# A change to a kernel

A Trainium2 kernel in raw Bass. Each change is traced through the code before it is run; then its result is given, and at the end why.

## The inputs

From the reference program:

~~~python
D_MODEL = 1024
BATCH = 1
SEQ = 256
DEPTH = 1
GLA_HEADS = 4
GLA_DK = D_MODEL // 8
GLA_DV = D_MODEL // 4
GLA_LOWRANK = 16
GLA_GATE_NORM = 16.0
GLA_CHUNK = 64
MOBA_HEADS = 8
MOBA_HD = D_MODEL // 8
MOBA_BLOCK = 256
MOBA_TOPK = 3
MOBA_Q_CHUNK = 16
ROPE_THETA = 500000.0
ROPE_DIM = MOBA_HD // 4
PEER_HEADS = 8
PEER_NKEYS = 128
PEER_N_EXPERTS = PEER_NKEYS * PEER_NKEYS
PEER_DKEY = 256
PEER_TOPK = 16
PEER_TOKEN_CHUNK = 128
DEEPNORM_ALPHA = (2.0 * DEPTH) ** 0.25
DEEPNORM_BETA = (8.0 * DEPTH) ** -0.25
LN_EPS = 1e-5
RMS_EPS = 1e-6
NEG_INF = -1e30
GLA_QK_W = GLA_HEADS * GLA_DK
GLA_V_W = GLA_HEADS * GLA_DV
MOBA_W = MOBA_HEADS * MOBA_HD
IN_SPLITS = (GLA_QK_W, GLA_QK_W, GLA_V_W, GLA_V_W, GLA_LOWRANK, MOBA_W, MOBA_W, MOBA_W, D_MODEL, D_MODEL)
IN_IS_VALUE = (False, False, True, False, False, False, False, True, False, False)
IN_WIDTH = sum(IN_SPLITS)
IN_SPLIT_POINTS = tuple(int(v) for v in np.cumsum(IN_SPLITS)[:-1])
def setup_inputs(seed: int = 0) -> dict:
    key = jax.random.key(seed)
    ks = jax.random.split(key, 16)
    f32 = jnp.float32
    def nrm(k, shape, s):
        return jax.random.normal(k, shape, f32) * s
    col_scale = jnp.concatenate([jnp.full((w,), DEEPNORM_BETA if is_v else 1.0, f32)
                                 for w, is_v in zip(IN_SPLITS, IN_IS_VALUE)])
    return {
        "x": nrm(ks[0], (BATCH, SEQ, D_MODEL), 1.0),
        "w_in": nrm(ks[1], (DEPTH, D_MODEL, IN_WIDTH), D_MODEL ** -0.5) * col_scale,
        "gla_w_decay": nrm(ks[2], (DEPTH, GLA_LOWRANK, GLA_QK_W), GLA_LOWRANK ** -0.5),
        "gla_b_decay": nrm(ks[3], (DEPTH, GLA_QK_W), 0.1),
        "gla_norm_g": 1.0 + nrm(ks[4], (DEPTH, GLA_DV), 0.02),
        "w_out": nrm(ks[5], (DEPTH, D_MODEL, D_MODEL), D_MODEL ** -0.5 * DEEPNORM_BETA),
        "ln1_g": 1.0 + nrm(ks[6], (DEPTH, D_MODEL), 0.02),
        "ln1_b": nrm(ks[7], (DEPTH, D_MODEL), 0.02),
        "peer_w_q": nrm(ks[8], (DEPTH, D_MODEL, PEER_HEADS * PEER_DKEY), D_MODEL ** -0.5),
        "peer_sub_keys": nrm(ks[9], (DEPTH, 2, PEER_NKEYS, PEER_DKEY // 2), (PEER_DKEY // 2) ** -0.5),
        "peer_u": nrm(ks[10], (DEPTH, PEER_N_EXPERTS, D_MODEL), D_MODEL ** -0.5),
        "peer_v": nrm(ks[11], (DEPTH, PEER_N_EXPERTS, D_MODEL), DEEPNORM_BETA),
        "ln2_g": 1.0 + nrm(ks[12], (DEPTH, D_MODEL), 0.02),
        "ln2_b": nrm(ks[13], (DEPTH, D_MODEL), 0.02),
    }
def setup_inputs(seed=0):
    import zlib
    import numpy as np
    out = dict(_drawn_inputs(seed))
    spreads = {}
    factors = {'gla_norm_g': 3.701, 'ln2_g': 2.89, 'ln2_b': 2.747}
    for name, (base, spread) in spreads.items():
        noise = np.random.default_rng([zlib.crc32(name.encode()), seed]).standard_normal(out[name].shape)
        drawn = base * np.exp(spread * noise) if base else spread * noise
        out[name] = __import__('jax').numpy.asarray(drawn.astype(out[name].dtype))
    for name, factor in factors.items():
        out[name] = (out[name] * factor).astype(out[name].dtype)
    return out
~~~

## The kernel

This version passes the check below. Parts that the changes do not touch are left out, as marked.

~~~python
import numpy as np
import concourse.bass as bass
from concourse import mybir
from concourse.alu_op_type import AluOpType as ALU
F32 = mybir.dt.float32
F32R = mybir.dt.float32r
BF16 = mybir.dt.bfloat16
U32 = mybir.dt.uint32
ACT = mybir.ActivationFunctionType
AX = mybir.AxisListType
P = 128
SEQ, D = 256, 1024
NT = SEQ // P
KC = D // P
W = 1024
NS = 4
AHEAD = NS - 1
GH, GDK, GDV, GLR, GC = 4, D // 8, D // 4, 16, 64
NCH = SEQ // GC
GATE_NORM = 16.0
MH, HD = 8, D // 8
HALF = HD // 8
THETA = 500000.0
PH, NK, TOPK = 8, 128, 16
ALPHA = 2.0 ** 0.25
LN_EPS, RMS_EPS, NEG = 1e-5, 1e-6, -1e30
LOWEST = -3.0e38
CW = 512
ORDER = (("q_b", 1024), ("k_b", 1024), ("v_b", 1024), ("q_a", 512), ("k_a", 512),
         ("v_a", 1024), ("r_a", 1024), ("gate_b", 1024), ("gate_a", 1024))
WIDTH_IN = (("q_a", 512), ("k_a", 512), ("v_a", 1024), ("r_a", 1024), ("lr", 16), ("q_b", 1024),
            ("k_b", 1024), ("v_b", 1024), ("gate_a", 1024), ("gate_b", 1024))
AT = {}
# ... lines 34 to 37 left out
PW = _o
NCHUNK = PW // CW
TILES_IN = NCHUNK * 4
TILES_OUT = D // P
TILES_Q = PH * 2
TILES_U = NK
TILES_V = NK
T_OUT = TILES_IN
T_Q = T_OUT + TILES_OUT
T_U = T_Q + TILES_Q
T_V = T_U + TILES_U
T_END = T_V + TILES_V
DVE_COLS = 3 * W // 4
LOOPED = 6
HEADS = 4 * LOOPED
HEAD_STEPS = dict(transposes=0, qk_copy=1, scores=2, maxima=3, exp=4, probs=5, probs_copy=6,
                  output=7, normalize=8)
GLA_TP, GLA_QK, GLA_WITHIN, GLA_COPIES = 47, (48, 49), 51, 52
SILU, TIMES_NORM = 49, (51, 52)
GLA_DS, GLA_STATE, GLA_OUT, GLA_SSQ, GLA_VAR = (53, 54, 55), (54, 55, 56), (56, 57), (57, 58), (58, 59)
GLA_SQRT, GLA_RMS = (59, 60), (60, 61)
GATE_B, TIMES_GATE_B, GATE_A, Y_HALF = 56, (57, 58), 60, 61
TAIL = 3
Y_LATE = 2
BLK = 4
HOTS = 2
RING = (0, 1)
SEL_BANKS = (6, 7)
VB = (0, 1, 6, 7)
NTMP = 2
CHUNKS = SEQ // BLK
HALF_CHUNKS = CHUNKS // NT
ONE_PER_TWO, ONE_PER_TILE = 28, 92
SEL_AT = (23, 83)
EXP_AT = (20, 79)
def after(c):
    if c < HALF_CHUNKS:
        return ONE_PER_TWO + 2 * c + 1
    return ONE_PER_TILE + c - HALF_CHUNKS
CHUNK_AFTER = {after(c): c for c in range(CHUNKS)}
FIRST_LATE = after(0) + 1
H_DONE = after(CHUNKS - 1) + 2
def late_tokens(u):
    return BLK * sum(after(c) < u for c in range(CHUNKS))
def routing_steps(t, u):
    if t == 0:
        return 2 - u % 2
    return int(u % 8 != 7)
class Tile:
    def __init__(self, first, i=None, per=0):
        self.first, self.i, self.per = first, i, per
        self.slot = first % NS
    def plus(self, n):
        return Tile(self.first + n, self.i, self.per)
    def number(self, add=0):
        return self.first + add if self.i is None else self.i * self.per + (self.first + add)
    def round(self, times=1, add=0):
        r = self.first // NS * times + add
        return r if self.i is None else self.i * (self.per // NS * times) + r
class Chain:
    def __init__(self, eng, sem, spare):
        self.eng, self.sem, self.spare = eng, sem, spare
        self.n, self.i, self.per = 0, None, 0
    def enter(self, i, per):
        self.i, self.per, self.start = i, per, self.n
    def leave(self, times):
        assert self.n - self.start == self.per, (self.n - self.start, self.per)
        self.n = self.start + times * self.per
        self.i = None
    def step(self, ins):
        ins.then_inc(self.sem, 1)
        self.n += 1
    def wait(self):
        if self.i is None:
            self.eng.wait_ge(self.sem, self.n)
        else:
            hold(self.eng, self.sem, self.i * self.per + self.n, self.spare)
    def do(self, ins):
        self.step(ins)
        self.wait()
def head_at(step, m):
    h, odd = divmod(m - HEADS - HEAD_STEPS[step], 2)
    return h if not odd and 0 <= h < MH else None
def hold(eng, sem, value, spare):
    eng.wait_ge(sem, value)
    eng.sem_inc(spare, 1)
def layer(nc, x, xT, w_lr, w_tiles_in, w_tiles_out, w_tiles_q, w_tiles_u, w_tiles_v, w_decay,
# ... lines 125 to 127 left out
    def place(name, shape, dt=F32, alias=None):
        size = int(np.prod(shape[1:])) * (2 if dt is BF16 else 4)
        offset = at[0] if alias is None else alias
        t = nc.alloc_sbuf_tensor_at(name, shape, dt, offset=offset)
        if alias is None:
            at[0] += (size + 31) // 32 * 32
        return t
# ... lines 135 to 141 left out
    xt = place("xt", [P, NT, D])
# ... lines 143 to 145 left out
    stats = place("stats", [P, NT, 2, 6])
    mv = place("mv", [P, NT, 2])
# ... lines 148 to 184 left out
    H = place("H", [P, NK, SEQ])
# ... lines 186 to 209 left out
    hhi = place("hhi", [P, NS, SEQ], F32R, alias=hot_at)
    hlo = place("hlo", [P, NS, SEQ], F32R, alias=hot_at + NS * SEQ * 4)
    g2b = place("g2b", [P, D], alias=act_at)
    b2b = place("b2b", [P, D], alias=act_at + D * 4)
    ps = nc.alloc_psum_tensor("ps", [P, 8, CW], F32)
    HID = (2, 3, 4, 5)
    Y_BANKS = (4, 5, 2, 3)
    DS_BANKS = ((4, 5), (6, 7), (4, 5))
    OUTB = (6, 7, 0, 1)
    names = ("raw_full0 raw_full1 raw_full2 raw_full3 in_xT0 in_xT1 in_xT2 in_xT3 in_lr in_x in_small "
             "in_ln1 in_ln2 hi_ready lo_ready_dve lo_ready_pool tiles_used evac_act evac_dve consts "
             "act_split_hi act_split_lo lr_done lr_copied z_done z_read roped mo_tp mo_qk mo_s mo_max "
             "mo_exp mo_pt mo_ptc mo_o mo_out gl_l gl_sum gl_exp gl_tp gl_qk gl_mm gl_ks gl_att gl_ds "
             "gl_state gl_o gl_ssq gl_var gl_sqrt gates_f gates_p gate_a_ready y_ready y_tp ln_var "
             "ln_shift ln_scaled ln_times_g ln_sqrt ln_done x1_tp ln_done0 out_ready0 q_copied sc_done "
             "sc_copied hid_used r_neg r_exp half_done sel_done sel_tp selT_done iotas_ready hot_ready "
             "hot_i_ready hot_j_ready g_done g_used merged w_hi w_lo out_ready stored dve_own "
             "pool_own act_own spare ").split()
    S = {n: nc.alloc_semaphore(n) for n in names}
    raw_full = [S[f"raw_full{n}"] for n in range(NS)]
    in_xT = [S[f"in_xT{n}"] for n in range(NS)]
    block = nc.Block()
    block.__enter__()
    def spare_hold(e, sem, value):
        hold(e, sem, value, S["spare"])
    @block.sync
    def _(sp):
        def load(tile, src, wait=True):
            if wait:
                sp.wait_ge(S["tiles_used"], tile.number(1 - NS))
            sp.dma_start(raw[:, tile.slot, :], src).then_inc(raw_full[tile.slot], 16)
        for k in range(NS):
            sp.dma_start(xraw[:, 2 * k:2 * k + 2, :], xT[:, 2 * k:2 * k + 2, :]).then_inc(in_xT[k], 16)
            load(Tile(k), w_tiles_in[k, :, :], wait=False)
        sp.dma_start(wlr[:, :, :], w_lr).then_inc(S["in_lr"], 16)
        for dst, src in ((wdec[:, :], w_decay), (bdec[:, :], b_decay), (rope_c[:, :, :], cos),
# ... lines 246 to 254 left out
        for t, ready in enumerate(("out_ready0", "out_ready")):
            for half in range(2):
                cols = slice(half * CW, (half + 1) * CW)
                sp.wait_ge(S[ready], half + 1)
                sp.dma_start(out[t * P:(t + 1) * P, cols], xt[:, t, cols]).then_inc(S["stored"], 16)
        sp.wait_ge(S["stored"], 32 * NT)
    @block.gpsimd
    def _(pool):
        own = Chain(pool, S["pool_own"], S["spare"])
        def split_lo(tile):
            pool.wait_ge(S["hi_ready"], tile.number(1))
            pool.tensor_tensor(wlo[:, tile.slot, DVE_COLS:], raw[:, tile.slot, DVE_COLS:],
                               whi[:, tile.slot, DVE_COLS:].bitcast(F32), ALU.subtract)\
                .then_inc(S["lo_ready_pool"], 1)
# ... lines 269 to 278 left out
        own.step(pool.affine_select(out=ident[:, :], in_=ident[:, :], compare_op=ALU.not_equal, fill=1.0,
                                    base=0, pattern=[[-1, P]], channel_multiplier=1))
# ... lines 281 to 284 left out
        own.do(pool.affine_select(out=chunk_mask[:, :], in_=chunk_mask[:, :], compare_op=ALU.is_ge,
                                  fill=0.0, base=0, pattern=[[1, P]], channel_multiplier=-1))
        own.do(pool.memset(chunk_mask[0:GC, GC:P], 0.0))
        pool.sem_inc(S["consts"], 1)
        for m in range(4):
            split_lo(Tile(m + AHEAD))
        pool.dma_start(xt[:, :, :], x.rearrange("(t p) d -> p t d", p=P)).then_inc(S["in_x"], 16)
        pool.dma_start(g1b[:, :], ln1_g.to_broadcast([P, D])).then_inc(S["in_ln1"], 16)
        pool.dma_start(b1b[:, :], ln1_b.to_broadcast([P, D])).then_inc(S["in_ln1"], 16)
# ... lines 294 to 296 left out
        def rope():
            pool.wait_ge(S["in_small"], 96)
            for t in range(NT):
# ... lines 300 to 304 left out
                for n, (a, b) in enumerate(((x1, c), (x2, sn), (x1, sn), (x2, c))):
                    own.step(pool.tensor_tensor(rope_t[:, n, :, :], a, b, ALU.mult))
                    if n % 2:
                        yield
                own.wait()
                own.step(pool.tensor_tensor(x1, rope_t[:, 0, :, :], rope_t[:, 1, :, :], ALU.subtract))
                own.do(pool.tensor_tensor(x2, rope_t[:, 2, :, :], rope_t[:, 3, :, :], ALU.add))
# ... lines 312 to 317 left out
        def ln_bias(b, done):
            for half in range(2):
                cols = slice(half * CW, (half + 1) * CW)
                pool.tensor_tensor(xt[:, 0, cols], xt[:, 0, cols], b[:, cols], ALU.add).then_inc(S[done], 1)
        for m in range(4 * LOOPED, T_Q - AHEAD):
            split_lo(Tile(m + AHEAD))
# ... lines 324 to 335 left out
        for k in range(AHEAD):
            tile = Tile(T_Q + k)
            pool.wait_ge(S["hi_ready"], tile.number(1))
            pool.tensor_tensor(wlo[:, tile.slot, :], raw[:, tile.slot, :], whi[:, tile.slot, :].bitcast(F32),
                               ALU.subtract).then_inc(S["lo_ready_pool"], 1)
            if k == 0:
                pool.wait_ge(S["in_ln1"], 32)
# ... lines 343 to 346 left out
        pool.wait_ge(S["ln_done"], 2)
        pool.tensor_copy(iota16[:, :], iota[:, 0:TOPK]).then_inc(S["iotas_ready"], 1)
        pool.tensor_copy(iota4[:, :, :], iota[:, :, None].to_broadcast([P, P, BLK])).then_inc(S["iotas_ready"], 1)
        with pool.Fori(1, TILES_Q // NS) as i:
            for k in range(NS):
                split_lo(Tile(T_Q + k, i, NS).plus(AHEAD))
        def scale_j(c):
            pool.wait_ge(S["hot_ready"], c + 1)
            if c >= HOTS:
                pool.wait_ge(S["g_done"], c + 1 - HOTS)
            pool.tensor_tensor(hot_j[:, c % HOTS, :, :], raw_ij[:, c % HOTS, 1, :, :].rearrange("p j n -> p n j"),
                               gateT[:, c * BLK:(c + 1) * BLK, None].to_broadcast([P, BLK, P]), ALU.mult)\
                .then_inc(S["hot_j_ready"], 1)
# ... lines 360 to 364 left out
        pool.wait_ge(S["tiles_used"], T_V)
# ... lines 366 to 377 left out
        own = Chain(act, S["act_own"], S["spare"])
        def split_hi(tile):
            act.wait_ge(raw_full[tile.slot], tile.round(16, 16))
            act.activation(whi[:, tile.slot, :], raw[:, tile.slot, :], ACT.Copy)\
                .then_inc(S["hi_ready"], 1)
        def evac(c, bank, dst, reg):
            if reg:
                spare_hold(act, S["tiles_used"], c)
            else:
                act.wait_ge(S["tiles_used"], c)
            act.activation(dst, ps[:, bank, :], ACT.Copy).then_inc(S["evac_act"], 1)
# ... lines 389 to 410 left out
        own.do(act.activation(l, l, ACT.Exp, scale=-1.0))
        act.activation(l, l, ACT.Ln, bias=1.0).then_inc(S["gl_l"], 1)
        scale = HD ** -0.5
        def gla_banks(t, h):
            return ps[:, ((6, 7), (4, 5))[t][h // 2], (h % 2) * GDV:(h % 2 + 1) * GDV]
        def y_high(b):
            act.wait_ge(S["y_tp"], b + 1)
            act.activation(ahi[:, 2 * b:2 * b + 2, :].rearrange("p k n -> p (k n)"), ps[:, Y_BANKS[b], :],
                           ACT.Copy).then_inc(S["act_split_hi"], 1)
        def gate_a_rest():
            act.wait_ge(S["tiles_used"], T_OUT)
            for t in range(NT):
                act.activation(proj[:, t, AT["gate_a"] + CW:AT["gate_a"] + D], ps[:, 2 + t, :], ACT.Sigmoid)\
                    .then_inc(S["gate_a_ready"], 1)
# ... lines 425 to 466 left out
                act.wait_ge(S["tiles_used"], T_OUT - 4)
# ... lines 468 to 487 left out
        def ln_sqrt(n, t):
            act.wait_ge(S["ln_var"], NT * n + t + 1)
            act.activation(rstd[:, t:t + 1], rstd[:, t:t + 1], ACT.Sqrt).then_inc(S["ln_sqrt"], 1)
        def layer_norm(n, t):
            ln_sqrt(n, t)
            act.wait_ge(S["ln_shift"], n + 1)
            act.activation(xt[:, t, :], xt[:, t, :], ACT.Identity, bias=shift[:, :], scale=rstd[:, t:t + 1])\
                .then_inc(S["ln_scaled"], 1)
# ... lines 496 to 515 left out
                act.wait_ge(S["tiles_used"], tile.number(1))
                act.activation(qs[:, k % 2, :], ps[:, HID[k], 0:SEQ], ACT.Copy).then_inc(S["q_copied"], 1)
        def widen_i(c):
            act.wait_ge(S["hot_ready"], c + 1)
            if c >= HOTS:
                act.wait_ge(S["g_done"], c + 1 - HOTS)
            act.activation(hot_i[:, c % HOTS, :, :], raw_ij[:, c % HOTS, 0, :, :].rearrange("p i n -> p n i"), ACT.Copy)\
                .then_inc(S["hot_i_ready"], 1)
        def split_h(tile):
            n = tile.number(-T_V)
            if tile.i is None:
                if tile.first - T_V >= NS:
                    act.wait_ge(S["tiles_used"], tile.number(1 - NS))
            else:
                spare_hold(act, S["tiles_used"], tile.number(1 - NS))
            src = H[:, n, :] if tile.i is None else H[:, bass.ds(n, 1), :].rearrange("p a n -> p (a n)")
            act.activation(hhi[:, tile.slot, :], src, ACT.Copy).then_inc(S["w_hi"], 1)
# ... lines 533 to 536 left out
            act.wait_ge(S["tiles_used"], T_U + u + 1)
# ... lines 538 to 571 left out
    def _(dve):
        own = Chain(dve, S["dve_own"], S["spare"])
        def split_lo(tile):
            dve.wait_ge(S["hi_ready"], tile.number(1))
            dve.tensor_tensor(wlo[:, tile.slot, 0:DVE_COLS], raw[:, tile.slot, 0:DVE_COLS],
                              whi[:, tile.slot, 0:DVE_COLS].bitcast(F32), ALU.subtract)\
                .then_inc(S["lo_ready_dve"], 1)
# ... lines 579 to 588 left out
                dve.wait_ge(S["tiles_used"], k + 1)
# ... lines 590 to 604 left out
                    spare_hold(dve, S["tiles_used"], tile.number(1))
                    dve.tensor_copy(proj[:, 1, bass.ds((i * 2 + k // 4) * CW, CW)],
                                    ps[:, 2 * (k // 4) + 1, :]).then_inc(S["evac_dve"], 1)
        def decay_sums():
# ... lines 609 to 615 left out
            for h in range(GH):
                own.step(dve.tensor_tensor_scan(gla[2][:, h, :, :].rearrange("p c t -> p (c t)"), scan_mask[:, :],
                                                gla[1][:, h, :, :].rearrange("p c t -> p (c t)"), 0.0,
                                                ALU.mult, ALU.add))
            own.wait()
            yield
            def rows(a):
                return a.rearrange("p h c t -> p (h c) t")
# ... lines 624 to 632 left out
        def normalize(h):
            dve.wait_ge(S["mo_exp"], 2 * h + 2)
            own.step(dve.reciprocal(rrow[:, h % 2, :], rowsum[:, h % 4, :]))
            dve.wait_ge(S["mo_o"], h + 1)
            own.wait()
            for t in range(NT):
                last = dve.tensor_scalar(proj[:, t, h * HD:(h + 1) * HD], ps[:, 7, t * P:(t + 1) * P],
                                         rrow[:, h % 2, t:t + 1], None, ALU.mult)
            last.then_inc(S["mo_out"], 1)
        sums = decay_sums()
        def gla_banks(t, h):
            return ps[:, ((6, 7), (4, 5))[t][h // 2], (h % 2) * GDV:(h % 2 + 1) * GDV]
        def y_low(b):
            dve.wait_ge(S["act_split_hi"], NS + b + 1)
            dve.tensor_tensor(alo[:, 2 * b:2 * b + 2, :].rearrange("p k n -> p (k n)"), ps[:, Y_BANKS[b], :],
                              ahi[:, 2 * b:2 * b + 2, :].rearrange("p k n -> p (k n)").bitcast(F32),
                              ALU.subtract).then_inc(S["act_split_lo"], 1)
        def y(t, half):
            z = proj[:, t, AT["r_a"] + half * CW:AT["r_a"] + (half + 1) * CW]
            yb = proj[:, t, half * CW:(half + 1) * CW]
            own.do(dve.tensor_tensor(z, z, proj[:, t, AT["gate_a"] + half * CW:AT["gate_a"] + (half + 1) * CW],
                                     ALU.mult))
            dve.tensor_tensor(yb, yb, z, ALU.add).then_inc(S["y_ready"], 1)
        for m in range(4 * LOOPED, T_OUT):
            c, q = divmod(m, 4)
# ... lines 658 to 676 left out
                    def part(n):
                        return gla[n][:, 2 * b:2 * b + 2, :, :].rearrange("p h c t -> p (h c t)")
# ... lines 679 to 695 left out
            for n in range(1, NCH - 1):
                if m == GLA_STATE[n]:
                    dve.wait_ge(S["gl_ds"], n + 1)
                    for h in range(GH):
                        bank = DS_BANKS[n][h // 2]
                        own.step(dve.scalar_tensor_tensor(out=state[:, n, h, :], in0=state[:, n - 1, h, :],
                                                          scalar=elast[:, h, n:n + 1],
                                                          in1=ps[:, bank, (h % 2) * GDV:(h % 2 + 1) * GDV],
                                                          op0=ALU.mult, op1=ALU.add))
                    own.wait()
                    dve.sem_inc(S["gl_state"], 1)
            for t in range(NT):
# ... lines 708 to 712 left out
                if m == GLA_RMS[t]:
# ... lines 714 to 716 left out
                    for h in range(GH):
                        f = proj[:, t, AT["r_a"] + h * GDV:AT["r_a"] + (h + 1) * GDV]
                        own.step(dve.scalar_tensor_tensor(out=f, in0=gla_banks(t, h),
                                                          scalar=rrms[:, t * GH + h:t * GH + h + 1], in1=f,
                                                          op0=ALU.mult, op1=ALU.mult))
                    own.wait()
            if m == Y_HALF:
                dve.wait_ge(S["gates_p"], 2 * NT)
# ... lines 725 to 731 left out
                next(sums, None)
            if q == 3 and c < NCHUNK - 2:
                dve.wait_ge(S["tiles_used"], m + 1)
                dve.tensor_copy(proj[:, 1, c * CW:(c + 1) * CW], ps[:, 2 * (c % 2) + 1, :])\
                    .then_inc(S["evac_dve"], 1)
        for t in range(NT):
            dve.wait_ge(S["gate_a_ready"], t + 2)
            y(t, 1)
        y_low(1)
        for k in range(TILES_OUT - AHEAD):
            split_lo(Tile(T_OUT + k + AHEAD))
            if k == Y_LATE - 1:
                y_low(2)
                y_low(3)
        def layer_norm(banks, n, g, b, tiles, done):
            def total(t):
                for half in range(2):
                    xs = xt[:, t, half * CW:(half + 1) * CW]
                    own.step(dve.scalar_tensor_tensor(out=xs, in0=xs, scalar=ALPHA, in1=ps[:, banks[2 * t + half], :],
                                                      op0=ALU.mult, op1=ALU.add))
                own.wait()
                for half in range(2):
                    own.step(dve.bn_stats(stats[:, t, half, :], xt[:, t, half * CW:(half + 1) * CW]))
                own.wait()
                own.do(dve.bn_aggr(mv[:, t, :], stats[:, t, :, :].rearrange("p a b -> p (a b)")))
                dve.tensor_scalar(rstd[:, t:t + 1], mv[:, t, 1:2], LN_EPS, None, ALU.add)\
                    .then_inc(S["ln_var"], 1)
            def apply(t):
                dve.wait_ge(S["ln_sqrt"], NT * n + t + 1)
                own.do(dve.reciprocal(rstd[:, t:t + 1], rstd[:, t:t + 1]))
                halves = [slice(half * CW, (half + 1) * CW) for half in range(2)]
                for cols in halves:
                    own.step(dve.scalar_tensor_tensor(out=xt[:, t, cols], in0=xt[:, t, cols], scalar=mv[:, t, 0:1],
                                                      in1=g[:, cols], op0=ALU.subtract, op1=ALU.mult))
                own.wait()
                for cols in halves:
                    dve.scalar_tensor_tensor(out=xt[:, t, cols], in0=xt[:, t, cols], scalar=rstd[:, t:t + 1],
                                             in1=b[:, cols], op0=ALU.mult, op1=ALU.add).then_inc(S[done], 1)
            dve.wait_ge(S["half_done"], n + 1)
            total(0)
            dve.wait_ge(S["ln_sqrt"], NT * n + 1)
            own.do(dve.reciprocal(rstd[:, 0:1], rstd[:, 0:1]))
            dve.scalar_tensor_tensor(out=shift[:, :], in0=mv[:, 0, 0:1], scalar=-1.0, in1=rstd[:, 0:1],
                                     op0=ALU.mult, op1=ALU.mult).then_inc(S["ln_shift"], 1)
            if n == 0:
                dve.wait_ge(S["ln_scaled"], 1)
                dve.tensor_tensor(xt[:, 0, :], xt[:, 0, :], g, ALU.mult).then_inc(S["ln_times_g"], 1)
            dve.wait_ge(S["tiles_used"], tiles)
            if n == 0:
                dve.sem_inc(S["lo_ready_dve"], AHEAD)
            total(1)
            if n == 0:
                x1_low(0)
            apply(1)
        def x1_low(t):
            for j in range(2):
                dve.wait_ge(S["act_split_hi"], NS + 4 + 2 * t + j + 1)
                part = (slice(None), slice(4 * j, 4 * j + 4), slice(t * P, (t + 1) * P))
                dve.tensor_tensor(alo[part], ps[:, 2 + 2 * t + j, :].rearrange("p (k n) -> p k n", n=P),
                                  ahi[part].bitcast(F32), ALU.subtract).then_inc(S["act_split_lo"], 1)
        dve.wait_ge(S["in_x"], 16)
        dve.wait_ge(S["in_ln1"], 32)
        layer_norm(OUTB, 0, g1b[:, :], b1b[:, :], T_Q, "ln_done")
        x1_low(1)
        def routing(t):
            dve_max, dve_idx = dve.max, dve.max_index
            flat = cand[:, :, :].rearrange("p a b -> p (a b)")
            vals = sel[:, 2, 1, :].rearrange("p (h k) -> p h k", k=TOPK)
            for h in range(PH):
                ids = topi[:, h // 4, 1, h % 4 * 2 * TOPK:(h % 4 + 1) * 2 * TOPK].rearrange("p (a k) -> p a k", a=2)
                at = pos[:, 1, h * TOPK:(h + 1) * TOPK]
                dve.wait_ge(S["sc_copied"], 2 * h + 2)
                s = [sc[:, 2 * h + a, t, :] for a in range(2)]
                for a in range(2):
                    own.step(dve_max(top[:, a, 0:8], s[a]))
                own.wait()
                for a in range(2):
                    own.step(dve_idx(ids[:, a, 0:8], top[:, a, 0:8], s[a]))
                yield
                own.wait()
                for a in range(2):
                    own.step(dve.match_replace(s[a], top[:, a, 0:8], s[a], LOWEST))
                own.wait()
                for a in range(2):
                    own.step(dve_max(top[:, a, 8:16], s[a]))
                yield
                own.wait()
                for a in range(2):
                    own.step(dve_idx(ids[:, a, 8:16], top[:, a, 8:16], s[a]))
# ... lines 821 to 837 left out
            dve.sem_inc(S["r_neg"], 1)
            yield
            dve.wait_ge(S["iotas_ready"], 2)
            for a in range(2):
                for q in range(2):
# ... lines 843 to 851 left out
        def gates(t):
            dve.wait_ge(S["r_exp"], t + 1)
            e = gdiff[:, 1, :].rearrange("p (h k) -> p h k", k=TOPK)
            own.do(dve.tensor_reduce(gsum[:, :], e, AX.X, ALU.add))
            own.do(dve.reciprocal(gsum[:, :], gsum[:, :]))
            own.do(dve.tensor_tensor(sel[:, 2, 1, :].rearrange("p (h k) -> p h k", k=TOPK), e,
                                     gsum[:, :, None].to_broadcast([P, PH, TOPK]), ALU.mult))
            dve.sem_inc(S["sel_done"], 1)
        def take_sel(t):
            dve.wait_ge(S["sel_tp"], t + 1)
            toks = slice(t * P, (t + 1) * P)
            own.step(dve.tensor_copy(selT[:, :, toks], ps[:, SEL_BANKS[t], 0:2 * P].rearrange("p (a n) -> p a n", a=2)))
            own.do(dve.tensor_copy(gateT[:, toks], ps[:, SEL_BANKS[t], 2 * P:3 * P]))
            dve.sem_inc(S["selT_done"], 1)
        def hots(c):
            if c >= HOTS:
                dve.wait_ge(S["hot_i_ready"], c + 1 - HOTS)
                dve.wait_ge(S["hot_j_ready"], c + 1 - HOTS)
            toks = slice(c * BLK, (c + 1) * BLK)
            dve.tensor_tensor(raw_ij[:, c % HOTS, :, :, :], iota4[:, None, :, :].to_broadcast([P, 2, P, BLK]),
                              selT[:, :, toks][:, :, None, :].to_broadcast([P, 2, P, BLK]), ALU.is_equal)\
                .then_inc(S["hot_ready"], 1)
        def into_h(c):
            there = after(c) + 1
            dve.wait_ge(S["g_done"], c + 1)
            dve.wait_ge(S["hid_used"], there)
            toks = slice(c * BLK, (c + 1) * BLK)
            g = ps[:, RING[c % 2], :].rearrange("p (n i) -> p i n", i=NK)
            dve.tensor_copy(H[:, there:NK, toks], g[:, there:NK, :])
            dve.tensor_tensor(H[:, 0:there, toks], H[:, 0:there, toks], g[:, 0:there, :], ALU.mult)\
                .then_inc(S["g_used"], 1)
        def merge(u):
            late = late_tokens(u)
            dve.wait_ge(S["hid_used"], u + 1)
            dve.wait_ge(S["g_used"], late // BLK)
            dve.tensor_tensor(H[:, u, 0:late], H[:, u, 0:late], gelu_late[:, u % NTMP, 0:late], ALU.mult)\
                .then_inc(S["merged"], 1)
        steps = routing(0)
        for k in range(TILES_Q):
            split_lo(Tile(T_Q + k + AHEAD))
            dve.wait_ge(S["sc_done"], k + 1)
            dve.tensor_copy(sc[:, k, :, :], ps[:, k % 2, 0:2 * NK].rearrange("p (t k) -> p t k", t=NT))\
                .then_inc(S["sc_copied"], 1)
            if k >= 2:
                for _ in range(routing_steps(0, k)):
                    next(steps, None)
        def split_h(tile):
            n = tile.number(-T_V)
            if tile.i is None:
                dve.wait_ge(S["w_hi"], n + 1)
                src = H[:, n, :]
            else:
                dve.wait_ge(S["w_hi"], tile.number(1 - T_V))
                src = H[:, bass.ds(n, 1), :].rearrange("p a n -> p (a n)")
            dve.tensor_tensor(hlo[:, tile.slot, :], src, hhi[:, tile.slot, :].bitcast(F32), ALU.subtract)\
                .then_inc(S["w_lo"], 1)
# ... lines 908 to 945 left out
    def _(pe):
        def tile_ready(tile):
            pe.wait_ge(S["lo_ready_dve"], tile.number(1))
            pe.wait_ge(S["lo_ready_pool"], tile.number(1))
        def three(out, ah, al, bh, bl, start, stop):
            pe.matmul(out, ah, bh, start=start, stop=False)
            pe.matmul(out, ah, bl, start=False, stop=False)
            return pe.matmul(out, al, bh, start=False, stop=stop)
        def project(tile, c2, q):
            tile_ready(tile)
            for t in range(NT):
                for kk in range(2):
                    k = 2 * q + kk
                    cols = slice(kk * CW, (kk + 1) * CW)
                    last = three(ps[:, 2 * c2 + t, :], ahi[:, k, t * P:(t + 1) * P], alo[:, k, t * P:(t + 1) * P],
                                 whi[:, tile.slot, cols], wlo[:, tile.slot, cols], k == 0, k == KC - 1)
            last.then_inc(S["tiles_used"], 1)
        for q in range(4):
            pe.wait_ge(S["act_split_lo"], q + 1)
# ... lines 965 to 983 left out
        def turn(dst, src):
            return pe.transpose(dst, src, ident[:, :])
        def head_transposes(h):
            pe.wait_ge(S["roped"], 1)
            if h > 0:
                pe.wait_ge(S["mo_qk"], h)
            for n, part in enumerate((0, D)):
                for t in range(NT):
                    last = turn(ps[:, 4, (2 * n + t) * P:(2 * n + t + 1) * P],
                                proj[:, t, part + h * HD:part + (h + 1) * HD])
            last.then_inc(S["mo_tp"], 1)
        def head_scores(h):
            pe.wait_ge(S["mo_qk"], h + 1)
            if h > 0:
                pe.wait_ge(S["mo_max"], h)
            a = qk[:, h % 2, :]
            pe.matmul(ps[:, 5, 0:P], a[:, 0:P], a[:, 2 * P:3 * P], start=True, stop=True)
            pe.matmul(ps[:, 5, P:3 * P], a[:, P:2 * P], a[:, 2 * P:4 * P], start=True, stop=True)\
                .then_inc(S["mo_s"], 1)
        def head_probs(h):
            pe.wait_ge(S["mo_exp"], 2 * h + 2)
            if h > 0:
                pe.wait_ge(S["mo_ptc"], h)
            for n in range(3):
                last = turn(ps[:, 6, n * P:(n + 1) * P], probs[:, h % 2, n * P:(n + 1) * P])
            last.then_inc(S["mo_pt"], 1)
        def head_output(h):
            pe.wait_ge(S["mo_ptc"], h + 1)
            if h > 0:
                pe.wait_ge(S["mo_out"], h)
            v = AT["v_b"] + h * HD
            pt = probsT[:, h % 2, :]
            pe.matmul(ps[:, 7, 0:P], pt[:, 0:P], proj[:, 0, v:v + HD], start=True, stop=True)
            pe.matmul(ps[:, 7, P:2 * P], pt[:, P:2 * P], proj[:, 0, v:v + HD], start=True, stop=False)
            pe.matmul(ps[:, 7, P:2 * P], pt[:, 2 * P:3 * P], proj[:, 1, v:v + HD], start=False, stop=True)\
                .then_inc(S["mo_o"], 1)
        def gla_transposes():
            pe.wait_ge(S["mo_out"], MH)
            for n, name in enumerate(("q_a", "k_a")):
                for h in range(GH):
                    for t in range(NT):
                        col = ((h % 2) * NT + t) * P
                        last = turn(ps[:, 4 + 2 * n + h // 2, col:col + P],
                                    proj[:, t, AT[name] + h * GDK:AT[name] + (h + 1) * GDK])
            last.then_inc(S["gl_tp"], 1)
        def flat(n, h):
            return gla[n][:, h, :, :].rearrange("p c t -> p (c t)")
        def gla_within():
            pe.wait_ge(S["gl_qk"], 2)
            for t in range(NT):
                for h in range(GH):
                    turn(ps[:, 4 + t, h * P:(h + 1) * P], flat(4, h)[:, t * P:(t + 1) * P])
            for t in range(NT):
                for h in range(GH):
                    last = pe.matmul(ps[:, 6 + t, h * P:(h + 1) * P], flat(1, h)[:, t * P:(t + 1) * P],
                                     flat(0, h)[:, t * P:(t + 1) * P], start=True, stop=True)
            last.then_inc(S["gl_mm"], 1)
# ... lines 1041 to 1067 left out
        for m in range(4 * LOOPED, T_OUT):
# ... lines 1069 to 1083 left out
                if m == GLA_DS[n]:
                    gla_increment(n)
            for t in range(NT):
                if m == GLA_OUT[t]:
                    gla_output(t)
        def turn_y(half):
            pe.wait_ge(S["y_ready"], NT * (half + 1))
            for b in (2 * half, 2 * half + 1):
                for kk in range(2):
                    for t in range(NT):
                        k = 2 * b + kk
                        last = turn(ps[:, Y_BANKS[b], (kk * NT + t) * P:(kk * NT + t + 1) * P],
                                    proj[:, t, k * P:(k + 1) * P])
                last.then_inc(S["y_tp"], 1)
        turn_y(0)
        def out_half(tile, k, t):
            for half in range(2):
                cols = slice(half * CW, (half + 1) * CW)
                last = three(ps[:, OUTB[2 * t + half], :], ahi[:, k, t * P:(t + 1) * P], alo[:, k, t * P:(t + 1) * P],
                             whi[:, tile.slot, cols], wlo[:, tile.slot, cols], k == 0, k == KC - 1)
            return last
        for k in range(TILES_OUT - TAIL):
            if k == Y_LATE:
                turn_y(1)
            pe.wait_ge(S["act_split_lo"], NS + k // 2 + 1)
            tile = Tile(T_OUT + k)
            tile_ready(tile)
            out_half(tile, k, 0)
            out_half(tile, k, 1).then_inc(S["tiles_used"], 1)
        pe.wait_ge(S["act_split_lo"], NS + 4)
        for t in range(NT):
            for k in range(TILES_OUT - TAIL, TILES_OUT):
                tile = Tile(T_OUT + k)
                tile_ready(tile)
                last = out_half(tile, k, t)
                if t == 1:
                    last.then_inc(S["tiles_used"], 1)
            if t == 0:
                last.then_inc(S["half_done"], 1)
        for t in range(NT):
            for j in range(2):
                pe.wait_ge(S[("ln_done0", "ln_done")[t]], j + 1)
                for k in range(4):
                    last = turn(ps[:, 2 + 2 * t + j, k * P:(k + 1) * P], xt[:, t, (4 * j + k) * P:(4 * j + k + 1) * P])
                last.then_inc(S["x1_tp"], 1)
        pe.wait_ge(S["act_split_lo"], NS + 8)
        def by_tokens(tile, bank):
            tile_ready(tile)
            for k in range(KC):
                cols = slice(k * P, (k + 1) * P)
                o = ps[:, bank, 0:SEQ]
                wh, wl = whi[:, tile.slot, cols], wlo[:, tile.slot, cols]
                last = three(o, wh, wl, ahi[:, k, :], alo[:, k, :], k == 0, k == KC - 1)
            last.then_inc(S["tiles_used"], 1)
        def scores(k, i=None):
            if i is None:
                pe.wait_ge(S["q_copied"], k + 1)
                if k >= 2:
                    pe.wait_ge(S["sc_copied"], k - 1)
            else:
                pe.wait_ge(S["q_copied"], i * 4 + (k + 1))
                pe.wait_ge(S["sc_copied"], i * 4 + (k - 1))
            for t in range(NT):
                last = pe.matmul(ps[:, k % 2, t * P:(t + 1) * P], qs[:, k % 2, t * P:(t + 1) * P], keys[:, k % 2, :],
                                 start=True, stop=True)
            last.then_inc(S["sc_done"], 1)
# ... lines 1150 to 1157 left out
        def sel_transposes(t):
            pe.wait_ge(S["sel_done"], t + 1)
            for a in range(3):
                last = turn(ps[:, SEL_BANKS[t], a * P:(a + 1) * P], sel[:, a, 1, :])
            last.then_inc(S["sel_tp"], 1)
        def gate_tables(b, n, i=None):
            if i is None:
# ... lines 1165 to 1175 left out
        def hidden(first, end, chunks=0, base=0):
            with pe.Fori(first // 4, end // 4) as i:
                for k in range(4):
                    pe.wait_ge(S["hid_used"], i * 4 + (k - 3))
                    by_tokens(Tile(T_U + k, i, 4), HID[k])
                    if chunks == 4 or chunks == 2 and k % 2 == 1:
                        n = k if chunks == 4 else k // 2
                        gate_tables(n % 2, (chunks, base + n - first // 4 * chunks), i)
# ... lines 1184 to 1186 left out
        sel_transposes(0)
        hidden(SEL_AT[0] + 1, ONE_PER_TWO)
        for k in range(4):
            m = ONE_PER_TWO + k
            pe.wait_ge(S["hid_used"], m - 3)
            by_tokens(Tile(T_U + m), HID[k])
            if k == 0:
                pe.wait_ge(S["sc_copied"], TILES_Q)
            if k % 2 == 1:
                gate_tables(k // 2, k // 2)
        hidden(ONE_PER_TWO + 4, SEL_AT[1] + 1, 2, 2)
        sel_transposes(1)
        hidden(SEL_AT[1] + 1, ONE_PER_TILE, 2, (SEL_AT[1] + 1 - ONE_PER_TWO) // 2)
        hidden(ONE_PER_TILE, after(CHUNKS - 1) + 1, 4, HALF_CHUNKS)
        hidden(after(CHUNKS - 1) + 1, TILES_U)
        def values(tile, t, start, stop):
            tok = slice(t * P, (t + 1) * P)
            for half in range(2):
                cols = slice(half * CW, (half + 1) * CW)
                o = ps[:, VB[2 * t + half], :]
                hh, hl = hhi[:, tile.slot, tok], hlo[:, tile.slot, tok]
                wh, wl = whi[:, tile.slot, cols], wlo[:, tile.slot, cols]
                pe.matmul(o, hh, wh, start=start, stop=False)
                pe.matmul(o, hh, wl, start=False, stop=False)
                last = pe.matmul(o, hl, wh, start=False, stop=stop)
            return last
        def values_ready(tile):
            pe.wait_ge(S["w_lo"], tile.number(1 - T_V))
            tile_ready(tile)
        pe.wait_ge(S["g_used"], CHUNKS)
        pe.wait_ge(S["selT_done"], NT)
        for k in range(4):
            tile = Tile(T_V + k)
            values_ready(tile)
            values(tile, 0, k == 0, False)
            values(tile, 1, k == 0, False).then_inc(S["tiles_used"], 1)
        with pe.Fori(1, TILES_V // 4 - 1) as i:
            for k in range(4):
                tile = Tile(T_V + k, i, 4)
                values_ready(tile)
                values(tile, 0, False, False)
                values(tile, 1, False, False).then_inc(S["tiles_used"], 1)
        for m in range(T_END - 4, T_END - TAIL):
            values_ready(Tile(m))
            values(Tile(m), 0, False, False)
            values(Tile(m), 1, False, False).then_inc(S["tiles_used"], 1)
        for t in range(NT):
            for m in range(T_END - TAIL, T_END):
                values_ready(Tile(m))
                last = values(Tile(m), t, False, m == T_END - 1)
                if t == 1:
                    last.then_inc(S["tiles_used"], 1)
            if t == 0:
                last.then_inc(S["half_done"], 1)
    block.__exit__(None, None, None)
def _columns(w_in):
    parts, o = {}, 0
    for name, width in WIDTH_IN:
        parts[name] = w_in[:, o:o + width]
        o += width
    return parts
def kernel(x, w_in, gla_w_decay, gla_b_decay, gla_norm_g, w_out, ln1_g, ln1_b,
           peer_w_q, peer_sub_keys, peer_u, peer_v, ln2_g, ln2_b):
    import concourse.bacc as _bacc
    from concourse.bass_utils import run_bass_kernel_spmd as _run
    c = np.ascontiguousarray
    a = {k: np.asarray(v) for k, v in dict(
        x=x, w_in=w_in, gla_w_decay=gla_w_decay, gla_b_decay=gla_b_decay, gla_norm_g=gla_norm_g, w_out=w_out,
        ln1_g=ln1_g, ln1_b=ln1_b, peer_w_q=peer_w_q, peer_sub_keys=peer_sub_keys, peer_u=peer_u,
# ... lines 1256 to 1279 left out
    args = [nc.dram_tensor(n, v.shape, mybir.dt.from_np(v.dtype), kind="ExternalInput").ap()
            for n, v in arrays.items()]
    args.append(nc.dram_tensor("out", (SEQ, D), F32, kind="ExternalOutput").ap())
# ... lines 1283 to 1286 left out
~~~

## The check

Each version is built for the chip and then run in the instruction-level simulator with its race detector on. The run must end, and the outputs must be finite and agree with the reference within bounds. A version can fail by a data race, a semaphore race, a deadlock, NaN or inf, wrong values, a read of memory that it has not written, or a refusal by the build. The simulator fills memory that was never written with NaN and refuses most reads of bytes that still belong to an earlier tile.

## Change 1, to the kernel above

~~~diff
--- before.py
+++ after.py
@@ -222,7 +222,7 @@
              "mo_exp mo_pt mo_ptc mo_o mo_out gl_l gl_sum gl_exp gl_tp gl_qk gl_mm gl_ks gl_att gl_ds "
              "gl_state gl_o gl_ssq gl_var gl_sqrt gates_f gates_p gate_a_ready y_ready y_tp ln_var "
              "ln_shift ln_scaled ln_times_g ln_sqrt ln_done x1_tp ln_done0 out_ready0 q_copied sc_done "
-             "sc_copied hid_used r_neg r_exp half_done sel_done sel_tp selT_done iotas_ready hot_ready "
+             "sc_copied hid_used r_neg r_exp bank_done sel_done sel_tp selT_done iotas_ready hot_ready "
              "hot_i_ready hot_j_ready g_done g_used merged w_hi w_lo out_ready stored dve_own "
              "pool_own act_own spare ").split()
     S = {n: nc.alloc_semaphore(n) for n in names}
@@ -744,14 +744,13 @@
                 y_low(2)
                 y_low(3)
         def layer_norm(banks, n, g, b, tiles, done):
-            def total(t):
-                for half in range(2):
-                    xs = xt[:, t, half * CW:(half + 1) * CW]
-                    own.step(dve.scalar_tensor_tensor(out=xs, in0=xs, scalar=ALPHA, in1=ps[:, banks[2 * t + half], :],
-                                                      op0=ALU.mult, op1=ALU.add))
-                own.wait()
-                for half in range(2):
-                    own.step(dve.bn_stats(stats[:, t, half, :], xt[:, t, half * CW:(half + 1) * CW]))
+            def total(t, half):
+                dve.wait_ge(S["bank_done"], 4 * n + 2 * t + half + 1)
+                xs = xt[:, t, half * CW:(half + 1) * CW]
+                own.do(dve.scalar_tensor_tensor(out=xs, in0=xs, scalar=ALPHA, in1=ps[:, banks[2 * t + half], :],
+                                                op0=ALU.mult, op1=ALU.add))
+                own.step(dve.bn_stats(stats[:, t, half, :], xs))
+            def variance(t):
                 own.wait()
                 own.do(dve.bn_aggr(mv[:, t, :], stats[:, t, :, :].rearrange("p a b -> p (a b)")))
                 dve.tensor_scalar(rstd[:, t:t + 1], mv[:, t, 1:2], LN_EPS, None, ALU.add)\
@@ -759,30 +758,30 @@
             def apply(t):
                 dve.wait_ge(S["ln_sqrt"], NT * n + t + 1)
                 own.do(dve.reciprocal(rstd[:, t:t + 1], rstd[:, t:t + 1]))
-                halves = [slice(half * CW, (half + 1) * CW) for half in range(2)]
-                for cols in halves:
-                    own.step(dve.scalar_tensor_tensor(out=xt[:, t, cols], in0=xt[:, t, cols], scalar=mv[:, t, 0:1],
-                                                      in1=g[:, cols], op0=ALU.subtract, op1=ALU.mult))
-                own.wait()
-                for cols in halves:
+                for half in range(2):
+                    cols = slice(half * CW, (half + 1) * CW)
+                    own.do(dve.scalar_tensor_tensor(out=xt[:, t, cols], in0=xt[:, t, cols], scalar=mv[:, t, 0:1],
+                                                    in1=g[:, cols], op0=ALU.subtract, op1=ALU.mult))
                     dve.scalar_tensor_tensor(out=xt[:, t, cols], in0=xt[:, t, cols], scalar=rstd[:, t:t + 1],
                                              in1=b[:, cols], op0=ALU.mult, op1=ALU.add).then_inc(S[done], 1)
-            dve.wait_ge(S["half_done"], n + 1)
-            total(0)
+            total(0, 0)
+            total(0, 1)
+            variance(0)
+            total(1, 0)
             dve.wait_ge(S["ln_sqrt"], NT * n + 1)
             own.do(dve.reciprocal(rstd[:, 0:1], rstd[:, 0:1]))
             dve.scalar_tensor_tensor(out=shift[:, :], in0=mv[:, 0, 0:1], scalar=-1.0, in1=rstd[:, 0:1],
                                      op0=ALU.mult, op1=ALU.mult).then_inc(S["ln_shift"], 1)
+            total(1, 1)
+            variance(1)
             if n == 0:
+                dve.wait_ge(S["tiles_used"], tiles)
+                dve.sem_inc(S["lo_ready_dve"], AHEAD)
                 dve.wait_ge(S["ln_scaled"], 1)
                 dve.tensor_tensor(xt[:, 0, :], xt[:, 0, :], g, ALU.mult).then_inc(S["ln_times_g"], 1)
-            dve.wait_ge(S["tiles_used"], tiles)
-            if n == 0:
-                dve.sem_inc(S["lo_ready_dve"], AHEAD)
-            total(1)
+            apply(1)
             if n == 0:
                 x1_low(0)
-            apply(1)
         def x1_low(t):
             for j in range(2):
                 dve.wait_ge(S["act_split_hi"], NS + 4 + 2 * t + j + 1)
@@ -1096,8 +1095,8 @@
                                     proj[:, t, k * P:(k + 1) * P])
                 last.then_inc(S["y_tp"], 1)
         turn_y(0)
-        def out_half(tile, k, t):
-            for half in range(2):
+        def out_half(tile, k, t, halves=(0, 1)):
+            for half in halves:
                 cols = slice(half * CW, (half + 1) * CW)
                 last = three(ps[:, OUTB[2 * t + half], :], ahi[:, k, t * P:(t + 1) * P], alo[:, k, t * P:(t + 1) * P],
                              whi[:, tile.slot, cols], wlo[:, tile.slot, cols], k == 0, k == KC - 1)
@@ -1112,14 +1111,15 @@
             out_half(tile, k, 1).then_inc(S["tiles_used"], 1)
         pe.wait_ge(S["act_split_lo"], NS + 4)
         for t in range(NT):
-            for k in range(TILES_OUT - TAIL, TILES_OUT):
-                tile = Tile(T_OUT + k)
-                tile_ready(tile)
-                last = out_half(tile, k, t)
-                if t == 1:
-                    last.then_inc(S["tiles_used"], 1)
-            if t == 0:
-                last.then_inc(S["half_done"], 1)
+            for half in range(2):
+                for k in range(TILES_OUT - TAIL, TILES_OUT):
+                    tile = Tile(T_OUT + k)
+                    tile_ready(tile)
+                    last = out_half(tile, k, t, (half,))
+                    if t == 1 and half == 1 and k < TILES_OUT - 1:
+                        last.then_inc(S["tiles_used"], 1)
+                last.then_inc(S["bank_done"], 1)
+        pe.sem_inc(S["tiles_used"], 1)
         for t in range(NT):
             for j in range(2):
                 pe.wait_ge(S[("ln_done0", "ln_done")[t]], j + 1)
@@ -1199,9 +1199,9 @@
         hidden(SEL_AT[1] + 1, ONE_PER_TILE, 2, (SEL_AT[1] + 1 - ONE_PER_TWO) // 2)
         hidden(ONE_PER_TILE, after(CHUNKS - 1) + 1, 4, HALF_CHUNKS)
         hidden(after(CHUNKS - 1) + 1, TILES_U)
-        def values(tile, t, start, stop):
+        def values(tile, t, start, stop, halves=(0, 1)):
             tok = slice(t * P, (t + 1) * P)
-            for half in range(2):
+            for half in halves:
                 cols = slice(half * CW, (half + 1) * CW)
                 o = ps[:, VB[2 * t + half], :]
                 hh, hl = hhi[:, tile.slot, tok], hlo[:, tile.slot, tok]
@@ -1231,13 +1231,11 @@
             values(Tile(m), 0, False, False)
             values(Tile(m), 1, False, False).then_inc(S["tiles_used"], 1)
         for t in range(NT):
-            for m in range(T_END - TAIL, T_END):
-                values_ready(Tile(m))
-                last = values(Tile(m), t, False, m == T_END - 1)
-                if t == 1:
-                    last.then_inc(S["tiles_used"], 1)
-            if t == 0:
-                last.then_inc(S["half_done"], 1)
+            for half in range(2):
+                for m in range(T_END - TAIL, T_END):
+                    values_ready(Tile(m))
+                    last = values(Tile(m), t, False, m == T_END - 1, (half,))
+                last.then_inc(S["bank_done"], 1)
     block.__exit__(None, None, None)
 def _columns(w_in):
     parts, o = {}, 0
~~~

### Trace

1. The diff, hunk by hunk.
- Names: `half_done` becomes `bank_done`.
- DVE `layer_norm`: `total(t)` splits into `total(t, half)` and `variance(t)`, with a `bank_done` wait per half. Touches `xt`, `stats`, `mv`, `rstd`, and PSUM banks `OUTB` = (6,7,0,1) or `VB` = (0,1,6,7).
- DVE `apply` runs half by half. The body is reordered: `total(1, 0)` comes before the reciprocal, `total(1, 1)` and `variance(1)` before the `ln_scaled` wait, and `x1_low(0)` after `apply(1)`. The `tiles_used` wait is kept only for n == 0.
- PE `out_half` gains `halves`. The tail loop runs t, half, k; `bank_done` rises once per bank; `tiles_used` rises on matmuls for k = 5 and 6, then by `pe.sem_inc(S["tiles_used"], 1)`.
- PE `values` gains `halves`. The last tail drops its `tiles_used` increments and raises `bank_done`.

2. `bank_done` counts. The output tail raises it four times in the order (t,half) = (0,0), (0,1), (1,0), (1,1), and the value tail raises it to 5..8. DVE waits for `4 * n + 2 * t + half + 1`: 1,2,3,4 for n=0 and 5,6,7,8 for n=1. Each increment is on the last matmul of the bank, and the Trainium skill states that matmuls complete in program order. Value 1 therefore means bank 6 holds all eight k. The order of totals (0,0), (0,1), (1,0), (1,1) matches.

3. Does DVE read a bank that PE still writes? At `bank_done` 1, DVE reads bank 6 and PE goes on to bank 7, then 0, then 1. In the value tail, banks 0, 1, 6, 7 are finished in that order. No bank is written again before its read, and different banks do not collide.

4. Accumulation. The main loop runs k = 0..4 with `start` at k = 0, and the tail k = 5, 6, 7 with `stop` at k = 7. Splitting by half gives each bank the same order of k. `values` passes `start` False in the tail and `stop` at `m == T_END - 1`, so the sums are unchanged.

5. `total` and `variance`. `own.do` on the scalar_tensor_tensor waits before `bn_stats` reads `xs`. `variance` starts with `own.wait()`, which covers both `bn_stats` of that tile: for t = 0 the second is the last step counted, and for t = 1 the intervening `own.do` calls only raise the count. `mv` is completed by `own.do` before `rstd` is formed. These orders hold.

6. `apply`. For half 0 the subtraction is `own.do`, then the add with `b` follows. Half 1 has disjoint columns. `rstd[:, 1:2]` has its reciprocal under `own.do` first. `xt` tile 1 was last read by `bn_stats`, which `variance(1)` waited for. No hazard.

7. Could the new order deadlock for n=0? DVE sends `ln_var` 1, does `total(1, 0)` and waits for `ln_sqrt` 1, which ACT gives from `ln_var` 1. `ln_shift` follows. `total(1, 1)` needs `bank_done` 4, and PE's tail needs nothing from this DVE stretch. `ln_scaled` needs `ln_shift`, already sent. `ln_times_g` precedes `apply(1)`, so Pool's `ln_bias` and the transposes of tile 0 can proceed even if ACT takes its x1 split before `ln_sqrt` 2. Moving `x1_low(0)` behind `apply(1)` blocks nothing printed: PE writes tile 1's transposes to banks 4 and 5, not 2 and 3. ACT lines 496 to 515 are left out.

8. `lo_ready_dve`. `dve.sem_inc(S["lo_ready_dve"], AHEAD)` still follows `tiles_used` T_Q, and DVE has also passed `bank_done` 4, so every earlier split of DVE has been consumed. It cannot run ahead of those increments.

9. Dropped `tiles_used` increments at the end. `values` for `T_END - 4` still raises the count to T_END-3. The last `load` or `split_h` asks for tile number minus 3, at most T_END-1-3 = T_END-4. No printed wait needs more, since `tiles` is now unused for n = 1 and `bank_done` 8 covers DVE.

10. `tiles_used` in the output tail. T_Q = T_OUT+8. After the main loop (k = 0..4) the count heads for T_OUT+5. At t=1, half=1 the last matmul of k=5 raises it to T_OUT+6, k=6 to T_OUT+7, and k=7 carries `bank_done` instead. `pe.sem_inc` gives the eighth. The total is right.

11. When does that eighth increment happen? Printed order: matmuls of k=7, `.then_inc(S["bank_done"], 1)`, then `pe.sem_inc(S["tiles_used"], 1)`, with no PE wait on `bank_done` between. The Trainium skill says that semaphore operations run on the sequencer, which waits only for earlier instructions to be dispatched, and that such a trailing increment is not a completion signal. TensorE's queue is 64 deep; k=5, 6 and 7 in the last half are only nine matmuls. Thus the increment can fire while the matmuls of k=6, or even k=5, are in flight, once their `tile_ready` waits are met.

12. Which waits see it? SP's `load` waits `tiles_used >= tile.number(1 - NS)`: T_Q+1 needs T_OUT+6, T_Q+2 needs T_OUT+7, T_Q+3 needs T_Q. The value T_OUT+7 can be made by the k=5 and k=6 matmuls, or by k=5 and the early `sem_inc`. In the second case tile T_OUT+6 is declared used while its matmul still reads `whi` and `wlo` of slot (T_OUT+6) % 4, the slot of T_Q+2. The wait can be met by different increments.

13. Does another chain protect the bytes? For T_Q+3, DVE's split follows its `bank_done` 4 wait. ACT's `split_hi` of T_Q+3 would be protected if it stands behind `ln_sqrt` 2 or `x1_tp`, in left-out lines. `raw` itself is safe: PE passed `tile_ready` before dispatching, so the splits had read it. For T_Q+1 and T_Q+2, ACT's wait in `split_hi` is `raw_full`, so the protection there is `tiles_used`, which is the ambiguous one. Even where the bytes are covered, the semaphore is not.

14. Contrast with other standalone increments. `dve.sem_inc(S["gl_state"], 1)` follows `own.wait()`, and `pool.sem_inc(S["consts"], 1)` follows `own.do`. The new PE increment has no such wait. Later `by_tokens` increments are fenced: PE first waits for `ln_done`, which follows `bank_done` 4.

15. Weighing. Sums, counts, banks and dependency order hold, and the wrong order needs a short timing window, so values would probably agree. The fault that remains is the `pe.sem_inc` on `tiles_used`, unordered with the completion increments of k=5 and k=6 and hence with SP's waits for T_OUT+6 and T_OUT+7. A race detector that follows completion should report a semaphore race first; a data race on `whi` is second. A detector that takes PE's semaphore updates in program order would let it pass.

Verdict before the run: it fails with a semaphore race (chance of passing: 38 in 100).

### Result

The version failed with a semaphore race.

~~~text
SemaphoreRace: PE (I-5918) increments semaphore 116:tiles_used from 71 to 72 and is not ordered after SP (I-7541)'s wait for it >= 69, which can be met by PE (I-5856) (incremented it to 69) and also by this update: on hardware the wait may pass after either.
~~~

## Trying a fix

Step 11 found it: I-5918 is the bare `pe.sem_inc`, taking `tiles_used` from 71 to T_Q = 72. SP's wait for 69 is T_Q's load, counting k = 4's increment (I-5856). The increment must follow the matmuls' completion; a PE wait for `bank_done` 4 supplies that.

~~~diff
--- before.py
+++ after.py
@@ -1120,4 +1120,5 @@
                         last.then_inc(S["tiles_used"], 1)
                 last.then_inc(S["bank_done"], 1)
+        pe.wait_ge(S["bank_done"], 4)
         pe.sem_inc(S["tiles_used"], 1)
         for t in range(NT):
~~~

`bank_done` reaches 4 on the last output matmul, which completes after the matmuls that raise `tiles_used` to 69, 70 and 71, so the increment to 72 now follows all of them. The wait needs only PE's own matmuls, and increments 5 to 8 come later, so it adds no deadlock and no count changes. The main risk is a second fault in the reordered `layer_norm` against left-out ACT or Pool lines, hidden until now; it looks small. Chance of passing: 86 in 100.

The patched version passed the check.

The run confirms that the wait for `bank_done` 4 orders the bare increment, and the check found no second fault. It was simulated, not run on a chip. This cures the fault: the increment to 72 now follows the completion of the matmuls behind 69, 70 and 71. It keeps the whole change. PE gives up running ahead there, but its next printed waits, for `ln_done0`, likely already depend on the fourth bank. No other bare PE increment is printed.

## Why change 1 failed

An increment that a wait did not count but that could help to meet it is safe only when it is ordered after that wait or after the increments that the wait counted; the bare one was ordered after neither. The Trainium skill's PSUM page gives the reason: a trailing sequencer increment follows dispatch, not completion. Before the change, k = 7's increment sat on its own matmul, and matmuls complete in program order.

On a chip the early increment is possible by that page. Whether `whi` would then be overwritten under a matmul depends on ACT lines left out and was not run.

The trace in hindsight. Step 11 decided it: "the increment can fire while the matmuls of k=6, or even k=5, are in flight". Step 10's counts recompute to 70, 71 and 72.

Step 15 is true but too narrow in "hence with SP's waits for T_OUT+6 and T_OUT+7". The reported wait is for T_OUT+5, which step 12's list omits. From the k = 4 increment to the bare one lie 36 tail matmuls (four banks, three tiles, three each), and no PE wait printed in that stretch depends on the k = 4 increment: even the load of the last tile, T_OUT+7, waits only for T_OUT+4, the k = 3 increment. So k = 4 belonged beside k = 5 and k = 6.

The data race on `whi` of steps 13 and 15 rested partly on left-out ACT lines. In the patched version `tiles_used` reaches T_Q only once all tail matmuls have completed. The result settles the doubt over a detector that takes PE's updates in program order.

To carry over. When a change moves a completion count from a matmul to a bare PE `sem_inc`, check every wait on that semaphore that the bare increment could help to meet, reaching back over all matmuls that may still be in flight, not only the last few. Where such a wait did not count the bare increment, that increment must be ordered after the wait or after the increments that the wait counted.
